# A change to a kernel

A Trainium2 kernel in raw Bass. Each change is traced through the code before it is run; then its result is given, and at the end why.

## The inputs

From the reference program:

~~~python
D_MODEL = 1024
BATCH = 1
SEQ = 256
DEPTH = 2
CHUNK = 64
Q_BLOCK = 128
PLE_DIM = 256
MLA_HEADS = 4
MLA_NOPE = 64
MLA_ROPE = 32
MLA_V = 64
MLA_Q_RANK = 192
MLA_KV_RANK = 128
ROPE_THETA = 10000.0
DIFF_HEADS = 4
DIFF_QK = 64
DIFF_V = 2 * DIFF_QK
SB_HEADS = 4
SB_D = 64
REL_BUCKETS = 32
REL_MAX_DIST = 128
N_EXPERTS = 16
N_GROUPS = 4
EXPERTS_PER_GROUP = N_EXPERTS // N_GROUPS
TOP_K = 2
D_EXPERT = 512
MLA_IN = MLA_Q_RANK + MLA_KV_RANK + MLA_ROPE
DIFF_IN = 2 * DIFF_HEADS * 2 * DIFF_QK + DIFF_HEADS * DIFF_V
SB_IN = 3 * SB_HEADS * SB_D
D_IN = MLA_IN + DIFF_IN + SB_IN
D_MIX = MLA_HEADS * MLA_V + DIFF_HEADS * DIFF_V + SB_HEADS * SB_D
DEEPNORM_ALPHA = (2 * DEPTH) ** 0.25
DEEPNORM_BETA = (8 * DEPTH) ** -0.25
EPS = 1e-5
NEG_INF = -1e30
N_META = 16
GRID_W = 64
BLOCK = 128
FRONT_PAD = BLOCK - N_META
EPS_2 = 1e-6
D_FF = 4 * D_MODEL
A_HEADS = 4
A_DK = 128
A_DV = 128
A_CHUNK = 64
A_CONV = 5
A_QKW = A_HEADS * A_DK
A_VW = A_HEADS * A_DV
B_HEADS = 8
B_KV = 2
def setup_inputs(seed=0):
    out = dict(first_inputs(seed))
    for name, value in second_inputs(seed + 1).items():
        if name != "x":
            out[name + "_2"] = value
    return out
def setup_inputs(seed=0):
    import zlib
    import numpy as np
    out = dict(_drawn_inputs(seed))
    spreads = {}
    factors = {'mla_q_norm': 8.0,
     'mla_kv_norm': 4.355,
     'attn_norm_g_2': 3.746,
     'a_out_norm_g_2': 6.909,
     'b_q_norm_g_2': 8.0,
     'b_k_norm_g_2': 8.0,
     'b_sink_2': 8.0,
     'c_q_norm_g_2': 8.0,
     'c_k_norm_g_2': 8.0}
    for name, (base, spread) in spreads.items():
        noise = np.random.default_rng([zlib.crc32(name.encode()), seed]).standard_normal(out[name].shape)
        drawn = base * np.exp(spread * noise) if base else spread * noise
        out[name] = __import__('jax').numpy.asarray(drawn.astype(out[name].dtype))
    for name, factor in factors.items():
        out[name] = (out[name] * factor).astype(out[name].dtype)
    return out
~~~

## The kernel

This version passes the check below. Parts that the changes do not touch are left out, as marked.

~~~python
import concourse.bass as bass
from concourse import mybir
from contextlib import ExitStack
import numpy as np
import math
F32 = mybir.dt.float32
F32R = mybir.dt.float32r
I32 = mybir.dt.int32
ALU = mybir.AluOpType
ACT = mybir.ActivationFunctionType
AX = mybir.AxisListType
P = 128
DM = 1024
KC = DM // P
S = 256
NT = S // P
# ... lines 17 to 20 left out
EPS = 1e-5
ALPHA = float((2 * DEPTH) ** 0.25)
MLA_H, MLA_NOPE, MLA_ROPE, MLA_V, MLA_QR, MLA_KVR = 4, 64, 32, 64, 192, 128
# ... lines 24 to 26 left out
DIFF_H, DIFF_QK, DIFF_V = 4, 64, 128
# ... lines 28 to 50 left out
N_META, GRID_W, LEVELS = 16, 64, 7
NT2 = NT + 1
LT = S + N_META
EPS2 = 1e-6
D_FF = 4 * DM
A_H, A_D, A_CONV = 4, 128, 5
A_W = A_H * A_D
NA = 3 * A_H
B_H, B_KV, B_HD, B_WIN = 8, 2, 64, 128
B_QW, B_KVW = B_H * B_HD, B_KV * B_HD
C_H, C_KV, C_HD = 8, 2, 128
C_QW, C_KVW = C_H * C_HD, C_KV * C_HD
GRP = 4
CONV_IN = LT + A_CONV - 1
BA = 4 * A_H
KVB = BA + 2 * B_KVW
TOKP = NT2 * P
def rows(t):
    return P if t < NT else N_META
# ... lines 70 to 97 left out
        half, blk = r >> lev & 1, r >> (lev + 1)
# ... lines 99 to 101 left out
    cut = n
# ... lines 103 to 122 left out
SLOT_W = 4096
def program(nc, A, out):
    ctx = ExitStack()
    with ctx:
        def sb(name, n, dt=F32):
            return ctx.enter_context(nc.sbuf_tensor(name, [P, n], dt))
        def sem(name):
            return ctx.enter_context(nc.semaphore(name))
        def sb_pair(name, n):
            at = (nc.sbuf_base + 31) // 32 * 32
            return sb(name, n), nc.alloc_sbuf_tensor_at(name + "_r", [P, n], F32R, offset=at)
        ps = ctx.enter_context(nc.psum_tensor("ps", [P, 8, 512], F32))
        ring, ring_r = sb_pair("ring", NSLOT * SLOT_W)
        consts = sb("consts", CONST1)
        h_t = sb("h", 3 * DM)
        hT_t, hT_r = sb_pair("hT", KC * 272)
        y_t, y_r = sb_pair("y", NT * DM)
# ... lines 140 to 149 stand in the diff
        def C(name):
# ... lines 151 to 159 left out
        bias = bias_t[:, :].rearrange("p (h w) -> p h w", h=DIFF_H)
# ... lines 161 to 163 left out
        def view(a, n, of=arena, **kw):
            v = of[:, a:a + n]
            if kw:
                pat = kw.pop("pat")
                v = v.rearrange(pat, **kw)
            return v
# ... lines 170 to 213 left out
        def tiny(n):
            a = free[0]
            free[0] += n
            return small[:, a:a + n]
        posq_i, rope_n = tiny(NT), tiny(2 * NT * HALF)
        posq = tiny(NT)
        ang = tiny(2 * NT * HALF)
# ... lines 221 to 230 stand in the diff
        posk_i = view(10816, S)
        posk = view(10816 + S, S)
        rel = view(10816 + 2 * S, 384)
# ... lines 234 to 241 left out
        g_sub = prm[:, MLA_QR + MLA_KVR:MLA_QR + MLA_KVR + DIFF_V]
# ... lines 243 to 252 left out
        qkvF = view(3312, NA * TOKP, pat="p (c s) -> p c s", c=NA)
        tz = view(7920, NT2 * A_W, pat="p (t n) -> p t n", t=NT2)
        tqb = view(9456, NT2 * B_QW, pat="p (t n) -> p t n", t=NT2)
        tkvb = view(10992, NT2 * KVB, pat="p (t n) -> p t n", t=NT2)
        cacc = view(11808, 8 * LT, pat="p (c s) -> p c s", c=8)
# ... lines 258 to 264 stand in the diff
            v = ring[:, WORK2 + a:WORK2 + a + n]
            if kw:
                v = v.rearrange(kw.pop("pat"), **kw)
            return v
        def heads(v):
            return v.rearrange("p (h d) -> p h d", h=4)
# ... lines 271 to 274 left out
        X_ = [heads(work(7168 + d * 2048, 512)) for d in range(2)]
        BT = [heads(work(7680 + d * 2048, 512)) for d in range(2)]
        state = [heads(work(10240 + d * 512, 512)) for d in range(2)]
        resid = [heads(work(11264 + d * 512, 512)) for d in range(2)]
# ... lines 279 to 284 stand in the diff
        w_pT = work(3584, 3 * 512, pat="p (b h q) -> p b h q", b=3, h=4)
        cq = view(0, NT * C_QW, pat="p (t n) -> p t n", t=NT)
        ckv = view(2048, NT2 * 2 * C_KVW, pat="p (t n) -> p t n", t=NT2)
        cqr = view(3584, NT * C_QW, pat="p (t n) -> p t n", t=NT)
        ckr = view(5632, NT2 * C_KVW, pat="p (t n) -> p t n", t=NT2)
# ... lines 290 to 319 left out
        ss2, rstd2, tA, tB = tiny2(32), tiny2(32), tiny2(32), tiny2(32)
        beta_t, g_t, sp_t, neg_a = tiny2(24), tiny2(24), tiny2(24), tiny2(8)
        gcl, egc, edec, egl = tiny2(48), tiny2(24), tiny2(24), tiny2(24)
        mx2, nm2, sm2, rs2, sk2 = tiny2(24), tiny2(24), tiny2(24), tiny2(24), tiny2(24)
        gqs = tiny2(P)
        eps2 = tiny2(1)
        beta3 = beta_t.rearrange("p (t c) -> p t c", t=NT2)
        g3 = g_t.rearrange("p (t c) -> p t c", t=NT2)
        sp3 = sp_t.rearrange("p (t c) -> p t c", t=NT2)
# ... lines 329 to 334 left out
        p_alog, p_dt, p_ag, p_bq, p_bk, p_sink, p_cq, p_ck = (row_par(n) for n in (8, 8, A_D, B_HD, B_HD, 8, C_HD, C_HD))
# ... lines 336 to 339 left out
        ab_mm, ab_ev = sem("ab_mm"), sem("ab_ev")
        conv_done, conv_act, sq_ready = sem("conv_done"), sem("conv_act"), sem("sq_ready")
        l2_mm, l2_root, l2_done = sem("l2_mm"), sem("l2_root"), sem("l2_done")
        tok_mm, tok_ev = sem("tok_mm"), sem("tok_ev")
        qn_ready, qT2_mm, qT2_ev = sem("qn_ready"), sem("qT2_mm"), sem("qT2_ev")
        s2_mm, s2_ready, s2_exp = sem("s2_mm"), sem("s2_ready"), sem("s2_exp")
        pT2_mm, pT2_ev, o2_mm, o2_ev = sem("pT2_mm"), sem("pT2_ev"), sem("o2_mm"), sem("o2_ev")
        decay_dve, decay_act, gc_mm = (sem(n) for n in ("decay_dve", "decay_act", "gc_mm"))
# ... lines 348 to 357 left out
        c_mm, c_ev = sem("c_mm"), sem("c_ev")
# ... lines 359 to 398 left out
        out_done = sem("out_done")
# ... lines 400 to 409 stand in the diff
        SCAN = [(s, d, ((2, 0, 1), (1, 0, 2))[d][s]) for s in range(3) for d in range(2)]
        def last_level(t, lev):
            return lev == (3 if t == 2 else LEVELS - 1)
        ATT = [[(t, g) for t in range(NT2) for g in range(B_KV)], [(t, g) for t in range(NT) for g in range(C_KV)]]
# ... lines 414 to 458 left out
        def _(sp):
# ... lines 460 to 537 left out
            for L in range(DEPTH):
# ... lines 539 to 548 left out
                else:
                    sp.wait_ge(f2_mm, 8 * 8)
                    ff_load(L, 0, 1, 0)
# ... lines 552 to 558 stand in the diff
                with sp.Fori(1, FF_TURNS) as i:
# ... lines 560 to 564 left out
                if L == 0:
                    sp.wait_ge(f1_mm, 4 * 7)
                    sp.dma_start(slot(0, KC), cols_of("w_qkv_c", C_QW, 2 * C_KVW)).then_inc(slot_full[0], 16)
# ... lines 568 to 572 left out
        def _(pool):
# ... lines 574 to 576 left out
        def _(pe):
            def mm(o, lhsT, rhs, a, z):
                return pe.matmul(o, lhsT, rhs, start=a, stop=z)
# ... lines 580 to 836 left out
            def attend(which, q, k, v, probs, pTs, kvw, tile_rows):
                steps, base = ATT[which], ATT_BASE[which]
                def score(i):
                    t, g = steps[i]
                    if i > 0:
                        pe.wait_ge(s2_ready, base + i)
                    for hd in range(GRP):
                        ins = mm(ps[0:tile_rows(t), hd, 0:LT], q(t, g, hd), k(g), True, True)
                    ins.then_inc(s2_mm, 1)
                score(0)
                for i, (t, g) in enumerate(steps):
                    r = tile_rows(t)
                    if i + 1 < len(steps):
                        score(i + 1)
                    pe.wait_ge(s2_exp, base + i + 1)
                    for b in range(NT2):
                        for hd in range(GRP):
                            ins = pe.transpose(ps[0:rows(b), 4 + b, hd * P:hd * P + r], probs[i % 2][0:r, hd, cols(b)], ident[0:r, 0:r])
                    ins.then_inc(pT2_mm, 1)
                    pe.wait_ge(pT2_ev, base + i + 1)
                    if i > 0:
                        pe.wait_ge(o2_ev, base + i)
                    for hd in range(GRP):
                        for b in range(NT2):
                            ins = mm(ps[0:r, 7, hd * kvw:(hd + 1) * kvw], pTs[0:rows(b), b, hd, 0:r], v(b, g), b == 0, b == NT2 - 1)
                    ins.then_inc(o2_mm, 1)
            normed_T(0, 0)
            for i, (s, j, t, n) in enumerate(AB_GROUPS):
                if i == 0 or AB_GROUPS[i - 1][0] != s:
                    pe.wait_ge(slot_full[s], ab_full[s])
                if i >= 4:
                    pe.wait_ge(ab_ev, i - 3)
                b = 4 + i % 4
                w = ring[:, s * SLOT_W:s * SLOT_W + KC * (KVB if s == 5 else 512)].rearrange("p (k n) -> p k n", k=KC)
                for k in range(KC):
                    if j is None:
                        ins = mm(ps[0:rows(t), b, 0:n], uT[:, k, cols(t)], w[:, k, 0:n], k == 0, k == KC - 1)
# ... lines 874 to 881 stand in the diff
                ins = pe.transpose(ps[:, 3, cols(t)], tkvb[0:rows(t), t, BA:BA + B_KVW], ident[0:rows(t), 0:rows(t)])
                ins.then_inc(qT2_mm, 1)
# ... lines 884 to 896 stand in the diff
            for t in range(NT2):
                for part in range(2):
# ... lines 899 to 901 left out
                    for hd in range(A_H):
# ... lines 903 to 908 stand in the diff
            mm(ps[:, 0, 24:48], ones[:, :], g_t, True, True).then_inc(gc_mm, 1)
            pe.wait_ge(decay_dve, 3)
# ... lines 911 to 1063 left out
        def _(act):
            chain = [0]
            def link(ins):
                ins.then_inc(act_chain, 1)
                chain[0] += 1
                act.wait_ge(act_chain, chain[0])
# ... lines 1070 to 1227 left out
            act.dma_start(bias_t[:, 0:CONST.shape[1] - CONST2], A["consts"][:, CONST2:]).then_inc(const2_load, 16)
# ... lines 1229 to 1231 left out
            act.dma_start(h[0:N_META, NT, :], A["meta"]).then_inc(const2_load, 16)
            def squares(n):
                for t in range(NT2):
                    link(act.activation(sq_junk, h[:, t, :], ACT.Square, scale=DM ** -0.5, accum_out=ss2[:, t:t + 1]))
                act.activation(tA[:, 0:1], ss2[:, 0:1], ACT.Copy).then_inc(sq_done, 1)
            def to_yT(n, tiles):
                for t in range(tiles):
                    for half in range(2 if t < NT else 1):
# ... lines 1240 to 1242 left out
                            ins = copy(uT[:, 4 * half:4 * half + 4, cols(t)], ps[:, 2 * t + half, :].rearrange("p (c s) -> p c s", c=4))
# ... lines 1244 to 1250 stand in the diff
                    r = tile_rows(t)
                    act.wait_ge(s2_ready, base + i + 1)
                    if which == 0:
                        act.activation(sk2[0:r, 4 * i:4 * i + 4], sk2[0:r, 4 * i:4 * i + 4], ACT.Exp)
                    for hd in range(GRP):
                        c = 4 * i + hd
                        ins = act.activation(probs[i % 2][0:r, hd, :], probs[i % 2][0:r, hd, :], ACT.Exp,
                                             bias=nm2[0:r, c:c + 1], accum_out=sm2[0:r, c:c + 1])
                    ins.then_inc(s2_exp, 1)
                exps(0)
                for i, (t, g) in enumerate(steps):
                    r = tile_rows(t)
                    if i + 1 < len(steps):
                        exps(i + 1)
                    act.wait_ge(pT2_mm, base + i + 1)
# ... lines 1266 to 1271 stand in the diff
                if i == 0:
# ... lines 1273 to 1275 left out
                if j is not None:
                    e = A_CONV // 2
                    copy(xc[:, 4 * s + j, e:e + N_META], ps[:, b, S:LT])
                    ins = copy(xc[:, 4 * s + j, e + N_META:e + LT], ps[:, b, 0:S])
                else:
# ... lines 1281 to 1312 stand in the diff
            act.activation(edec, edec, ACT.Exp).then_inc(decay_act, 1)
            step = 0
            for ti, t in enumerate((2, 0, 1)):
                for d in range(2):
                    act.wait_ge(dec_arg, 2 * ti + d + 1)
                    act.activation(T_[d], T_[d], ACT.Exp).then_inc(dec_exp, 1)
                for d in range(2):
                    act.wait_ge(t_mm, 2 * ti + d + 1)
                    copy(T_[d], heads(ps[:, 6 + d, :])).then_inc(t_ev, 1)
                for lev in range(1, 4 if t == 2 else LEVELS):
                    for d in range(2):
                        act.wait_ge(x_mm, step + 1)
                        copy(X_[d], heads(ps[:, 2 + d, :])).then_inc(x_ev, 1)
                        step += 1
            act.activation(tz, tz, ACT.Silu).then_inc(z_silu, 1)
# ... lines 1328 to 1362 left out
            for i, (s, t, c0) in enumerate(C_GROUPS):
                act.wait_ge(c_mm, i + 1)
                dst = cq[:, t, c0:c0 + 512] if s else ckv[0:rows(t), t, :]
# ... lines 1366 to 1371 left out
            for g in range(C_KV):
                copy(cKT[:, g, :], ps[:, 4 + g, 0:LT]).then_inc(qT2_ev, 1)
# ... lines 1374 to 1377 left out
        def _(dve):
            chain = [0]
            def link(ins):
                ins.then_inc(dve_chain, 1)
                chain[0] += 1
                dve.wait_ge(dve_chain, chain[0])
            def tt(o, a, b, op):
                return dve.tensor_tensor(o, a, b, op)
            def ts(o, a, s1, s2, op0, op1=ALU.bypass):
                return dve.tensor_scalar(o, a, s1, s2, op0, op1)
# ... lines 1388 to 1400 stand in the diff
            dve.tensor_copy(posq, posq_i.bitcast(I32)).then_inc(dve_chain, 1)
            chain[0] += 1
            link(dve.tensor_copy(posk, posk_i.bitcast(I32)))
# ... lines 1404 to 1415 left out
            ts(ang, ang, -PI_IN, PI_IN, ALU.max, ALU.min).then_inc(ang_ready, 1)
# ... lines 1417 to 1425 left out
            with dve.Fori(0, NEDGE // 2) as e:
                for d in range(2):
                    a, _ = CAT["t5_edge"]
# ... lines 1429 to 1435 left out
            for l in range(DEPTH):
# ... lines 1437 to 1442 left out
                dve.tensor_copy(rope_m[:, 64:66], lam).then_inc(lam_ready, 1)
                dve.wait_ge(u_ev, NU * l + 2)
                lat_q, lat_k = u1[:, :, 0:MLA_QR], u1[:, :, MLA_QR:MLA_QR + MLA_KVR]
# ... lines 1446 to 1453 stand in the diff
                    if t == 0:
# ... lines 1455 to 1503 left out
                for t in range(NT):
# ... lines 1505 to 1513 left out
                    ts(nm[:, 8 * t:8 * t + 8], mx[:, 8 * t:8 * t + 8], -1.0, None, ALU.mult).then_inc(s_ready, 1)
# ... lines 1515 to 1523 left out
                for t in range(NT):
                    dve.wait_ge(o_mm, 4 * l + 3 + t)
                    o = y[:, t, 256:768].rearrange("p (h d) -> p h d", h=DIFF_H)
# ... lines 1527 to 1537 stand in the diff
                dve.wait_ge(z_log, l + 1)
                stt(zt, zm, 0.0, zt, ALU.max, ALU.add).then_inc(z_sp, 1)
                dve.wait_ge(z_sum, l + 1)
                tt(zm, zm, ps[:, 4:8, 0:384], ALU.subtract).then_inc(z_arg, 1)
                def layer_norm(n, add):
                    dve.wait_ge(ln_load, 32 * (n + 1))
                    for t in range(NT):
                        for half in range(2):
                            c = slice(half * 512, half * 512 + 512)
# ... lines 1547 to 1556 stand in the diff
                    dve.wait_ge(ln_done, 2 * (n + 1))
                    dve.tensor_copy(rope_m[:, 0:1], h[:, 0, 0:1]).then_inc(ln_used, 1)
# ... lines 1559 to 1692 left out
            def normed(n, g_, split=False):
# ... lines 1694 to 1698 left out
                for t in range(NT2):
                    for half in range(2 if t < NT else 1):
# ... lines 1701 to 1704 left out
                        shape = [P, 4, P] if t < NT else [P, KC, N_META]
                        tt(uT[:, k, cols(t)], src, g_[:, k].unsqueeze(2).to_broadcast(shape), ALU.mult).then_inc(uT_full if split else uT_ev, 1)
                if split:
                    for i, (k, c) in enumerate(UT_PIECES):
                        dve.wait_ge(uT_hi_ev, 5 * (n // 2) + i + 1)
                        tt(uT_lo[:, k, c], uT[:, k, c], uT_hi[:, k, c].bitcast(F32), ALU.subtract).then_inc(uT_ev, 1)
            def add_tiles(tiles, wait, bank):
                for half in range(2):
                    for t in range(tiles):
                        wait(half, t)
# ... lines 1715 to 1721 stand in the diff
                    r = tile_rows(t)
                    c = slice(4 * i, 4 * i + 4)
                    dve.wait_ge(s2_mm, base + i + 1)
                    if i >= 2:
                        dve.wait_ge(pT2_mm, base + i - 1)
                    if which == 0:
                        for hd in range(GRP):
                            slope = 2.0 ** (-8.0 * (4 * g + hd + 1) / B_H)
                            ins = stt(probs[i % 2][0:r, hd, :], C(f"neg_dist{t}")[0:r, :], slope, ps[0:r, hd, 0:LT], ALU.mult, ALU.add)
                        link(ins)
                        link(dve.tensor_reduce(mx2[0:r, c], probs[i % 2][0:r, :, :], AX.X, ALU.max))
                        link(tt(mx2[0:r, c], mx2[0:r, c], p_sink[0:r, 4 * g:4 * g + 4], ALU.max))
                        link(tt(sk2[0:r, c], p_sink[0:r, 4 * g:4 * g + 4], mx2[0:r, c], ALU.subtract))
                    else:
                        link(dve.tensor_copy(probs[i % 2][0:r, :, :], ps[0:r, 0:4, 0:LT]))
                        link(dve.tensor_reduce(mx2[0:r, c], probs[i % 2][0:r, :, :], AX.X, ALU.max))
                    ts(nm2[0:r, c], mx2[0:r, c], -1.0, None, ALU.mult).then_inc(s2_ready, 1)
                masked(0)
                for i, (t, g) in enumerate(steps):
                    if i + 1 < len(steps):
                        masked(i + 1)
                    r = tile_rows(t)
                    c = slice(4 * i, 4 * i + 4)
                    dve.wait_ge(s2_exp, base + i + 1)
                    if which == 0:
                        link(tt(sm2[0:r, c], sm2[0:r, c], sk2[0:r, c], ALU.add))
                    link(dve.reciprocal(rs2[0:r, c], sm2[0:r, c]))
                    dve.wait_ge(o2_mm, base + i + 1)
# ... lines 1750 to 1772 stand in the diff
            dve.memset(xc[:, :, CONV_IN - 2:CONV_IN], 0.0)
            dve.memset(qkvF[:, :, LT:TOKP], 0.0)
            dve.memset(tz[:, NT, :], 0.0)
            dve.memset(tqb[:, NT, :], 0.0)
# ... lines 1777 to 1806 stand in the diff
                link(ts(a, xc[:, c, 0:LT], conv_w[:, c, 0:1], None, ALU.mult))
                for j in range(1, A_CONV):
                    ins = stt(a, xc[:, c, j:j + LT], conv_w[:, c, j:j + 1], a, ALU.mult, ALU.add)
# ... lines 1810 to 1835 stand in the diff
            step = 0
            shape4 = [P, A_H, P]
            incl = [C("tri_le").unsqueeze(1).to_broadcast(shape4), C("tri_ge").unsqueeze(1).to_broadcast(shape4)]
# ... lines 1839 to 1842 left out
            for ti, t in enumerate((2, 0, 1)):
                for d in range(2):
                    c = slice(t * 8 + d * 4, t * 8 + d * 4 + 4)
                    link(tt(BT[d], incl[d], g_t[:, c].unsqueeze(2).to_broadcast(shape4), ALU.mult))
                    tt(X_[d], eye, beta_t[:, c].unsqueeze(2).to_broadcast(shape4), ALU.mult).then_inc(row_in, 1)
# ... lines 1848 to 1876 left out
            for i, (s, d, t) in enumerate(SCAN):
# ... lines 1878 to 1881 left out
                if s > 0:
# ... lines 1883 to 1885 left out
                    tt(resid[d], resid[d], bc(beta_t), ALU.mult).then_inc(r_ready, 1)
                    link(tt(BT[d], heads(ps[:, 2 + d, :]), bc(egc), ALU.mult))
                    link(tt(O, O, BT[d], ALU.add))
                else:
                    tt(resid[d], vtok[:, t, :, :], bc(beta_t), ALU.mult).then_inc(r_ready, 1)
                if s < 2:
# ... lines 1892 to 1894 left out
                    dve.tensor_copy(tB[:, 0:1], kdec[d][:, 0, 0:1]).then_inc(kdec_ready, 1)
# ... lines 1896 to 1899 left out
                if s == 0:
                    dve.tensor_copy(state[d], heads(ps[:, d, :])).then_inc(st_ready, 1)
# ... lines 1902 to 1911 stand in the diff
                n = FF_N[L]
                normed(2 * L + 1, mlp_g[:, L, :], split=True)
                if L == 0:
                    dve.memset(tA[:, 0:1], 0.0).then_inc(f2_ev, KC)
                    dve.memset(tA[:, 1:2], 0.0).then_inc(f1_relu, 4)
                    dve.memset(tA[:, 2:3], 0.0).then_inc(f1_ev, 8)
                link(dve.memset(accT, 0.0))
                def low_part(U, n, d, q):
                    dve.wait_ge(hi_ready, U + 1)
                    tt(ff_unit(ring_r, d, q), ff_unit(ring, d, q), ff_hi[n % HI_BUFS].bitcast(F32), ALU.subtract).then_inc(lo_ready, 1)
                def squares_of_relu(j, d):
# ... lines 1923 to 1926 left out
                    tt(fh_lo[d][:, :, 0:FF_N[L]], fh[d][:, :, 0:FF_N[L]], fh_hi[d][:, :, 0:FF_N[L]].bitcast(F32), ALU.subtract).then_inc(f1_ev, 4)
# ... lines 1928 to 1949 left out
            def add_tiles_back(L):
                for t in range(FF_TILES[L]):
                    for half in range(2):
                        dve.wait_ge(back_mm, 6 * L + 2 * t + half + 1)
                        c = slice(half * 512, half * 512 + 512)
                        r = rows(t)
                        tt(h[0:r, t, c], h[0:r, t, c], ps[0:r, 2 * t + half, :], ALU.add).then_inc(h_ready, 1)
# ... lines 1957 to 1963 stand in the diff
                xe = x.rearrange("p h (d two) -> p h d two", two=2)
# ... lines 1965 to 1982 stand in the diff
# ... lines 1983 to 2023 left out
~~~

## The check

Each version is built for the chip and then run in the instruction-level simulator with its race detector on. The run must end, and the outputs must be finite and agree with the reference within bounds. A version can fail by a data race, a semaphore race, a deadlock, NaN or inf, wrong values, a read of memory that it has not written, or a refusal by the build. The simulator fills memory that was never written with NaN and refuses most reads of bytes that still belong to an earlier tile.

## Change 1, to the kernel above

~~~diff
--- before.py
+++ after.py
@@ -140,10 +140,10 @@
         ln_par = sb("ln_par", 2 * DM)
         bias_t = sb("bias", DIFF_H * 384)
         arena_at = (nc.sbuf_base + 31) // 32 * 32
-        arena, arena_r = sb_pair("arena", 14000)
+        arena, arena_r = sb_pair("arena", 13984)
         FF_HI = 10880
         ff_hi_r = nc.alloc_sbuf_tensor_at("ff_hi_r", [P, 2 * UNIT], F32R, offset=arena_at + 4 * FF_HI)
-        small = sb("small", 760)
+        small = sb("small", 770)
         prm = sb("prm", MLA_QR + MLA_KVR + DIFF_V + 4 * DIFF_QK)
         ones = sb("ones", P)
         small2 = sb("small2", 671)
@@ -221,10 +221,10 @@
         rope_cs = tiny(2 * NT * HALF)
         rope_m = tiny(128)
         k_rot = tiny(NT * MLA_ROPE)
-        ssq, rstd, rs_a, rs_xh = tiny(4), tiny(4), tiny(4), tiny(4)
+        ssq, rstd, rs_a = tiny(8), tiny(8), tiny(8)
         mx, nm, sm, rs = tiny(16), tiny(16), tiny(16), tiny(16)
         lam, lam_e = tiny(2), tiny(2)
-        bn6, mv2 = tiny(12), tiny(2)
+        bn6, mv2 = tiny(12), tiny(2 * NT)
         scores, sel = tiny(NT * NE), tiny(NT * NE)
         r6, gs, gm1, gf, gl = tiny(NT * NG * 6), tiny(NT * NG), tiny(NT), tiny(NT * NG), tiny(NT)
         gate_t = tiny(NT * NE)
@@ -258,7 +258,6 @@
         ktok = view(0, NT2 * A_W, pat="p (t h d) -> p t h d", t=NT2, h=A_H)
         vtok = view(1536, NT2 * A_W, pat="p (t h d) -> p t h d", t=NT2, h=A_H)
         yb = tqb
-        sq_w = cacc.rearrange("p c s -> p (c s)")[:, 0:B_QW]
         qp = y_t[:, 0:NT2 * B_QW].rearrange("p (t n) -> p t n", t=NT2)
         WORK2 = 2 * SLOT_W
         def work(a, n, **kw):
@@ -279,6 +278,7 @@
         vnew = [heads(work(12288 + d * 512, 512)) for d in range(2)]
         kdec = [heads(work(13312 + d * 512, 512)) for d in range(2)]
         oacc = work(14336, NT2 * A_W, pat="p (t n) -> p t n", t=NT2)
+        sq_w = work(2 * SLOT_W, NT2 * (B_QW + B_KVW), pat="p (h d) -> p h d", d=B_HD)
         qpT = work(0, 4 * LT, pat="p (h s) -> p h s", h=4)
         kpT = work(1088, LT)
         w_prob = [work(1408 + i * 1088, 4 * LT, pat="p (h w) -> p h w", h=4) for i in range(2)]
@@ -400,10 +400,10 @@
         MOE_TURNS = NE // 2
         FF_TURNS = D_FF // 512 // 2
         AB_GROUPS = [(s, j, None, P) for s in range(3) for j in range(4)] \
-            + [(s, None, t, n) for s, n in ((3, A_W), (4, B_QW), (5, KVB)) for t in range(NT2)]
+            + [(s, None, t, n) for s, n in ((5, KVB), (4, B_QW), (3, A_W)) for t in range(NT2)]
         NAB = len(AB_GROUPS)
         AB_LAST = [max(i for i, g in enumerate(AB_GROUPS) if g[0] == s) + 1 for s in range(6)]
-        C_GROUPS = [(4, t, 0) for t in range(NT)] + [(5, t, 512) for t in range(NT)] + [(0, t, C_QW) for t in range(NT2)]
+        C_GROUPS = [(4 + half, t, 512 * half) for t in range(NT) for half in range(2)] + [(0, t, C_QW) for t in range(NT2)]
         NCG = len(C_GROUPS)
         UNITS = [(t, d) for t in (2, 0, 1) for d in range(2)]
         LEVEL_STEPS = [(t, lev, d) for t in (2, 0, 1) for lev in range(1, 4 if t == 2 else LEVELS) for d in range(2)]
@@ -552,7 +552,7 @@
                     ff_load(L, 1, 0, 1)
                     ff_load(L, 1, 1, 1)
                     for half in range(2):
-                        sp.wait_ge(c_mm, NT * (half + 1))
+                        sp.wait_ge(c_mm, 2 * NT - 1 + half)
                         sp.dma_start(slot(4 + half, KC), cols_of("w_out_c", half * 512, 512)).then_inc(slot_full[4 + half], 16)
                     sp.wait_ge(c_mm, NCG)
                     ff_load(L, 0, 0, 0)
@@ -874,8 +874,14 @@
                     else:
                         ins = mm(ps[:, b, 0:LT], w[:, k, j * P:(j + 1) * P], uT[:, k, :], k == 0, k == KC - 1)
                 ins.then_inc(ab_mm, 1)
+            for c in range(2 * A_H):
+                pe.wait_ge(sq_ready, c + 1)
+                if c >= 4:
+                    pe.wait_ge(l2_root, c - 3)
+                mm(ps[:, c % 4, 0:LT], ones[:, :], cacc[:, c, :], True, True).then_inc(l2_mm, 1)
             pe.wait_ge(ab_ev, NAB)
             pe.wait_ge(qn_ready, 1)
+            pe.wait_ge(l2_root, 2 * A_H)
             for t in range(NT2):
                 for hp in range(4):
                     ins = pe.transpose(ps[:, t, hp * P:hp * P + rows(t)], qp[0:rows(t), t, hp * P:(hp + 1) * P], ident[0:rows(t), 0:rows(t)])
@@ -884,13 +890,6 @@
             pe.wait_ge(qT2_ev, 4)
             attend(0, lambda t, g, hd: qpT[64 * g:64 * g + 64, hd, cols(t)], lambda g: kpT[64 * g:64 * g + 64, :],
                    lambda b, g: tkvb[0:rows(b), b, BA + B_KVW + g * B_HD:BA + B_KVW + (g + 1) * B_HD], w_prob, w_pT, B_HD, rows)
-            for c in range(2 * A_H):
-                pe.wait_ge(sq_ready, c + 1)
-                if c >= 4:
-                    pe.wait_ge(l2_root, c - 3)
-                elif c == 0:
-                    pe.wait_ge(s2_ready, len(ATT[0]))
-                mm(ps[:, c % 4, 0:LT], ones[:, :], cacc[:, c, :], True, True).then_inc(l2_mm, 1)
             pe.wait_ge(l2_done, 2 * A_H)
             pe.wait_ge(pT2_ev, len(ATT[0]))
             pe.wait_ge(o2_ev, len(ATT[0]))
@@ -903,6 +902,7 @@
                         ins = pe.transpose(ps[:, 4 + n % 4, hd * P:(hd + 1) * P], qkvF[:, (1 + part) * A_H + hd, t * P:(t + 1) * P], ident)
                     ins.then_inc(tok_mm, 1)
             pe.wait_ge(decay_dve, 2)
+            pe.wait_ge(s2_ready, len(ATT[0]))
             for t in range(NT2):
                 for d in range(2):
                     mm(ps[:, 0, t * 8 + d * 4:t * 8 + d * 4 + 4], C("tri_le" if d == 0 else "tri_ge"), g3[:, t, d * 4:d * 4 + 4], True, True)
@@ -1244,7 +1244,7 @@
                         else:
                             ins = copy(uT[:, :, cols(t)], ps[:, 4, 0:KC * N_META].rearrange("p (c s) -> p c s", c=KC))
                         ins.then_inc(yT_ev, 1)
-            def attend(which, probs, pTs, tile_rows):
+            def attend(which, probs, pTs, tile_rows, between=None):
                 steps, base = ATT[which], ATT_BASE[which]
                 def exps(i):
                     t, g = steps[i]
@@ -1266,6 +1266,8 @@
                     for b in range(NT2):
                         ins = copy(pTs[0:rows(b), b, :, 0:r], heads(ps[0:rows(b), 4 + b, :])[:, :, 0:r])
                     ins.then_inc(pT2_ev, 1)
+                    if between:
+                        between(i)
             act.wait_ge(const2_load, 80)
             squares(0)
             for i, (s, j, t, n) in enumerate(AB_GROUPS):
@@ -1281,32 +1283,39 @@
                     dst = {3: tz, 4: tqb, 5: tkvb}[s]
                     ins = copy(dst[0:rows(t), t, 0:n], ps[0:rows(t), b, 0:n])
                 ins.then_inc(ab_ev, 1)
+                c = i - 2
+                if 0 <= c < NA:
+                    act.wait_ge(conv_done, c + 1)
+                    act.activation(qkvF[:, c, 0:S], cacc[:, c % 8, N_META:LT], ACT.Silu)
+                    act.activation(qkvF[:, c, S:LT], cacc[:, c % 8, 0:N_META], ACT.Silu).then_inc(conv_act, 1)
+                c -= NA
+                if c == 0:
+                    act.wait_ge(conv_act, NA)
+                if 0 <= c < 2 * A_H:
+                    act.activation(cacc[:, c, :], qkvF[:, c, 0:LT], ACT.Square).then_inc(sq_ready, 1)
+            for c in range(NAB - 2 - NA, 2 * A_H):
+                act.activation(cacc[:, c, :], qkvF[:, c, 0:LT], ACT.Square).then_inc(sq_ready, 1)
+            for c in range(2 * A_H):
+                act.wait_ge(l2_mm, c + 1)
+                act.activation(cacc[:, c, :], ps[:, c % 4, 0:LT], ACT.Sqrt, bias=eps2).then_inc(l2_root, 1)
             act.wait_ge(qT2_mm, 3)
             for t in range(NT2):
                 copy(qpT[:, :, cols(t)], heads(ps[:, t, :])[:, :, 0:rows(t)]).then_inc(qT2_ev, 1)
             copy(kpT, ps[:, 3, 0:LT]).then_inc(qT2_ev, 1)
-            attend(0, w_prob, w_pT, rows)
-            for c in range(NA):
-                act.wait_ge(conv_done, c + 1)
-                act.activation(qkvF[:, c, 0:S], cacc[:, c % 8, N_META:LT], ACT.Silu)
-                act.activation(qkvF[:, c, S:LT], cacc[:, c % 8, 0:N_META], ACT.Silu).then_inc(conv_act, 1)
-            act.wait_ge(conv_act, NA)
-            for c in range(2 * A_H):
-                act.activation(cacc[:, c, :], qkvF[:, c, 0:LT], ACT.Square).then_inc(sq_ready, 1)
-            for c in range(2 * A_H):
-                act.wait_ge(l2_mm, c + 1)
-                act.activation(cacc[:, c, :], ps[:, c % 4, 0:LT], ACT.Sqrt, bias=eps2).then_inc(l2_root, 1)
+            def decays(i):
+                if i == 1:
+                    act.wait_ge(decay_dve, 1)
+                    for t in range(NT2):
+                        r = rows(t)
+                        act.activation(beta3[0:r, t, :], tkvb[0:r, t, 0:8], ACT.Sigmoid)
+                    link(act.activation(neg_a, p_alog, ACT.Exp))
+                    link(act.activation(tA[:, 0:24], sp_t, ACT.Abs))
+                    link(act.activation(tA[:, 0:24], tA[:, 0:24], ACT.Exp, scale=-1.0))
+                    act.activation(tA[:, 0:24], tA[:, 0:24], ACT.Ln, bias=1.0).then_inc(decay_act, 1)
+            attend(0, w_prob, w_pT, rows, decays)
             for n in range(6):
                 act.wait_ge(tok_mm, n + 1)
                 copy((ktok, vtok)[n % 2][:, n // 2, :, :], heads(ps[:, 4 + n % 4, :])).then_inc(tok_ev, 1)
-            act.wait_ge(decay_dve, 1)
-            for t in range(NT2):
-                r = rows(t)
-                act.activation(beta3[0:r, t, :], tkvb[0:r, t, 0:8], ACT.Sigmoid)
-            link(act.activation(neg_a, p_alog, ACT.Exp))
-            link(act.activation(tA[:, 0:24], sp_t, ACT.Abs))
-            link(act.activation(tA[:, 0:24], tA[:, 0:24], ACT.Exp, scale=-1.0))
-            act.activation(tA[:, 0:24], tA[:, 0:24], ACT.Ln, bias=1.0).then_inc(decay_act, 1)
             act.wait_ge(decay_dve, 3)
             act.activation(egc, gcl[:, 0:24], ACT.Exp)
             act.activation(egl, gcl[:, 24:48], ACT.Exp)
@@ -1388,13 +1397,13 @@
             def stt(o, a, s, b, op0, op1, acc=None):
                 return dve.scalar_tensor_tensor(o, a, s, b, op0, op1, accum_out=acc)
             def rsqrt(o, x, n):
-                a, xh = rs_a[:, 0:n], rs_xh[:, 0:n]
+                newton(o, x, rs_a[:, 0:n])
+            def newton(o, x, a):
                 link(ts(o.bitcast(I32), x.bitcast(I32), 1, None, ALU.logical_shift_right))
                 link(ts(o.bitcast(I32), o.bitcast(I32), -1.0, float(0x5F3759DF), ALU.mult, ALU.add))
-                link(ts(xh, x, -0.5, None, ALU.mult))
-                for _ in range(4):
-                    link(tt(a, o, o, ALU.mult))
-                    link(tt(a, a, xh, ALU.mult))
+                for _ in range(3):
+                    link(stt(a, o, -0.5, x, ALU.mult, ALU.mult))
+                    link(tt(a, a, o, ALU.mult))
                     link(stt(o, a, 1.5, o, ALU.add, ALU.mult))
             dve.wait_ge(const_load, 16)
             dve.wait_ge(pos_load, 48)
@@ -1446,8 +1455,8 @@
                 for t in range(NT):
                     link(stt(cqn[:, t, :], lat_q[:, t, :], 1.0 / MLA_QR, lat_q[:, t, :], ALU.mult, ALU.mult, ssq[:, t:t + 1]))
                     link(stt(ckn[:, t, :], lat_k[:, t, :], 1.0 / MLA_KVR, lat_k[:, t, :], ALU.mult, ALU.mult, ssq[:, 2 + t:3 + t]))
-                link(ts(ssq, ssq, EPS, None, ALU.add))
-                rsqrt(rstd, ssq, 4)
+                link(ts(ssq[:, 0:4], ssq[:, 0:4], EPS, None, ALU.add))
+                rsqrt(rstd[:, 0:4], ssq[:, 0:4], 4)
                 for t in range(NT):
                     link(stt(cqn[:, t, :], lat_q[:, t, :], rstd[:, t:t + 1], g_qn, ALU.mult, ALU.mult))
                     ins = stt(ckn[:, t, :], lat_k[:, t, :], rstd[:, 2 + t:3 + t], g_kvn, ALU.mult, ALU.mult)
@@ -1527,11 +1536,16 @@
                     dve.tensor_copy(o.rearrange("p h d -> p (h d)"), ps[:, 4 + t, :]).then_inc(o_ev, 1)
                     dve.wait_ge(o_ev, 4 * l + 3 + t)
                     for hd in range(DIFF_H):
-                        link(stt(rope_m, o[:, hd, :], 1.0 / DIFF_V, o[:, hd, :], ALU.mult, ALU.mult, ssq[:, hd:hd + 1]))
-                    link(ts(ssq, ssq, EPS, None, ALU.add))
-                    rsqrt(rstd, ssq, 4)
+                        i = 4 * t + hd
+                        link(stt(rope_m, o[:, hd, :], 1.0 / DIFF_V, o[:, hd, :], ALU.mult, ALU.mult, ssq[:, i:i + 1]))
+                link(ts(ssq, ssq, EPS, None, ALU.add))
+                rsqrt(rstd, ssq, 8)
+                for t in range(NT):
+                    o = y[:, t, 256:768].rearrange("p (h d) -> p h d", h=DIFF_H)
                     for hd in range(DIFF_H):
-                        link(stt(o[:, hd, :], o[:, hd, :], rstd[:, hd:hd + 1], g_sub, ALU.mult, ALU.mult))
+                        i = 4 * t + hd
+                        ins = stt(o[:, hd, :], o[:, hd, :], rstd[:, i:i + 1], g_sub, ALU.mult, ALU.mult)
+                link(ins)
                 dve.tensor_copy(rope_m[:, 0:1], rstd[:, 0:1]).then_inc(prm_used, 1)
                 dve.wait_ge(z_mm, l + 1)
                 tt(zm, ps[:, 0:4, 0:384], C("sb_mask").unsqueeze(1).to_broadcast([P, SB_H, 384]), ALU.add).then_inc(z_ready, 1)
@@ -1547,10 +1561,11 @@
                             link(stt(h[:, t, c], h[:, t, c], ALPHA, add(t, half), ALU.mult, ALU.add))
                         for half in range(2):
                             link(dve.bn_stats(bn6[:, 6 * half:6 * half + 6], h[:, t, half * 512:half * 512 + 512]))
-                        link(dve.bn_aggr(mv2, bn6))
-                        link(ts(ssq[:, 0:1], mv2[:, 1:2], EPS, None, ALU.add))
-                        rsqrt(rstd[:, 0:1], ssq[:, 0:1], 1)
-                        link(ts(h[:, t, :], h[:, t, :], mv2[:, 0:1], rstd[:, 0:1], ALU.subtract, ALU.mult))
+                        link(dve.bn_aggr(mv2[:, 2 * t:2 * t + 2], bn6))
+                    link(ts(ssq[:, 0:NT], mv2.rearrange("p (t k) -> p t k", k=2)[:, :, 1], EPS, None, ALU.add))
+                    rsqrt(rstd[:, 0:NT], ssq[:, 0:NT], NT)
+                    for t in range(NT):
+                        link(ts(h[:, t, :], h[:, t, :], mv2[:, 2 * t:2 * t + 1], rstd[:, t:t + 1], ALU.subtract, ALU.mult))
                         link(tt(h[:, t, :], h[:, t, :], ln_g, ALU.mult))
                         ins = tt(h[:, t, :], h[:, t, :], ln_b, ALU.add)
                         ins.then_inc(ln_done, 1)
@@ -1715,7 +1730,7 @@
                         c = slice(half * 512, half * 512 + 512)
                         r = rows(t)
                         tt(h[0:r, t, c], h[0:r, t, c], ps[0:r, bank(half, t), :], ALU.add).then_inc(h_ready, 1)
-            def attend(which, probs, dst, kvw, tile_rows):
+            def attend(which, probs, dst, kvw, tile_rows, between=None):
                 steps, base = ATT[which], ATT_BASE[which]
                 def masked(i):
                     t, g = steps[i]
@@ -1750,23 +1765,25 @@
                     o = dst[0:r, t, 4 * g * kvw:4 * (g + 1) * kvw].rearrange("p (h d) -> p h d", h=GRP)
                     tt(o, ps[0:r, 7, 0:4 * kvw].rearrange("p (h d) -> p h d", h=GRP),
                        rs2[0:r, c].unsqueeze(2).to_broadcast([r, GRP, kvw]), ALU.mult).then_inc(o2_ev, 1)
+                    if between:
+                        between(i)
             def rsqrt2(o, x, n):
-                a, xh = tA[:, 0:n], tB[:, 0:n]
-                link(ts(o.bitcast(I32), x.bitcast(I32), 1, None, ALU.logical_shift_right))
-                link(ts(o.bitcast(I32), o.bitcast(I32), -1.0, float(0x5F3759DF), ALU.mult, ALU.add))
-                link(ts(xh, x, -0.5, None, ALU.mult))
-                for _ in range(4):
-                    link(tt(a, o, o, ALU.mult))
-                    link(tt(a, a, xh, ALU.mult))
-                    link(stt(o, a, 1.5, o, ALU.add, ALU.mult))
-            def head_norm(o, x, g_, junk, n, d, r, ss, rst):
-                shape = [r, n, d]
-                link(tt(junk, x, x, ALU.mult))
-                link(dve.tensor_reduce(ss[0:r, :], junk, AX.X, ALU.add))
-                link(ts(ss, ss, 1.0 / d, EPS2, ALU.mult, ALU.add))
-                rsqrt2(rst, ss, n)
-                link(tt(x, x, rst[0:r, :].unsqueeze(2).to_broadcast(shape), ALU.mult))
-                link(tt(o, x, g_[0:r, :].unsqueeze(1).to_broadcast(shape), ALU.mult))
+                newton(o, x, tA[:, 0:n])
+            def head_norms(items):
+                c = 0
+                for o, x, g_, junk, r in items:
+                    for hd in range(x.shape[1]):
+                        ins = stt(junk[:, hd, :], x[:, hd, :], 1.0 / x.shape[2], x[:, hd, :], ALU.mult, ALU.mult, ss2[0:r, c:c + 1])
+                        c += 1
+                link(ins)
+                link(ts(ss2[:, 0:c], ss2[:, 0:c], EPS2, None, ALU.add))
+                rsqrt2(rstd2[:, 0:c], ss2[:, 0:c], c)
+                c = 0
+                for o, x, g_, junk, r in items:
+                    for hd in range(x.shape[1]):
+                        ins = stt(o[:, hd, :], x[:, hd, :], rstd2[0:r, c:c + 1], g_[0:r, :], ALU.mult, ALU.mult)
+                        c += 1
+                link(ins)
             dve.wait_ge(const2_load, 80)
             normed(0, attn_g[:, 0, :])
             dve.memset(xc[:, :, 0:2], 0.0)
@@ -1777,30 +1794,8 @@
             dve.memset(ss2, 1.0)
             link(dve.memset(tkvb[:, NT, :], 0.0))
             dve.memset(small2[:, free2[0]:free2[0] + 1], 0.0).then_inc(pad_zero, 1)
-            dve.wait_ge(ab_ev, NAB)
-            link(ts(gqs[:, 0:B_HD], p_bq, B_HD ** -0.5, None, ALU.mult))
-            for t in range(NT2):
-                x = tqb[:, t, :].rearrange("p (h d) -> p h d", d=B_HD)
-                junk = sq_w.rearrange("p (h d) -> p h d", d=B_HD)
-                link(tt(junk, x, x, ALU.mult))
-                link(dve.tensor_reduce(ss2[:, 0:8], junk, AX.X, ALU.add))
-                x = tkvb[:, t, BA:BA + B_KVW].rearrange("p (h d) -> p h d", d=B_HD)
-                link(tt(junk[:, 0:2, :], x, x, ALU.mult))
-                link(dve.tensor_reduce(ss2[:, 8:10], junk[:, 0:2, :], AX.X, ALU.add))
-                link(ts(ss2[:, 0:10], ss2[:, 0:10], 1.0 / B_HD, EPS2, ALU.mult, ALU.add))
-                rsqrt2(rstd2[:, 0:10], ss2[:, 0:10], 10)
-                x2 = tkvb[:, t, BA:BA + B_KVW].rearrange("p (h d) -> p h d", d=B_HD)
-                link(tt(x2, x2, rstd2[:, 8:10].unsqueeze(2).to_broadcast([P, 2, B_HD]), ALU.mult))
-                link(tt(x2, x2, p_bk.unsqueeze(1).to_broadcast([P, 2, B_HD]), ALU.mult))
-                x = tqb[:, t, :].rearrange("p (h d) -> p h d", d=B_HD)
-                link(tt(x, x, rstd2[:, 0:8].unsqueeze(2).to_broadcast([P, B_H, B_HD]), ALU.mult))
-                for g in range(B_KV):
-                    o = qp[:, t, :].rearrange("p (h g d) -> p h g d", g=B_KV, d=B_HD)[:, :, g, :]
-                    ins = tt(o, x[:, 4 * g:4 * g + 4, :], gqs[:, 0:B_HD].unsqueeze(1).to_broadcast([P, 4, B_HD]), ALU.mult)
-                    link(ins)
-            dve.tensor_copy(tA[:, 0:1], rstd2[:, 0:1]).then_inc(qn_ready, 1)
-            attend(0, w_prob, yb, B_HD, rows)
             for c in range(NA):
+                dve.wait_ge(ab_ev, c + 1)
                 if c >= 8:
                     dve.wait_ge(conv_act, c - 7)
                 a = cacc[:, c % 8, :]
@@ -1810,26 +1805,42 @@
                     if j < A_CONV - 1:
                         link(ins)
                 ins.then_inc(conv_done, 1)
-            link(dve.memset(beta_t, 0.0))
-            link(dve.memset(g_t, 0.0))
-            link(dve.memset(sp_t, 0.0))
+            dve.wait_ge(ab_ev, 4 * 3 + 2 * NT2)
+            link(ts(gqs[:, 0:B_HD], p_bq, B_HD ** -0.5, None, ALU.mult))
+            w_q, w_k = [], []
             for t in range(NT2):
-                r = rows(t)
-                ins = tt(sp3[0:r, t, :], tkvb[0:r, t, 8:16], p_dt[0:r, :], ALU.add)
-                link(ins)
-            dve.tensor_copy(tB[:, 0:1], sp_t[:, 0:1]).then_inc(decay_dve, 1)
-            for c in range(2 * A_H):
-                dve.wait_ge(l2_root, c + 1)
-                link(dve.reciprocal(cacc[:, c, :], cacc[:, c, :]))
-                stt(qkvF[:, c, 0:LT], qkvF[:, c, 0:LT], A_D ** -0.5 if c < A_H else 1.0, cacc[:, c, :], ALU.mult, ALU.mult).then_inc(l2_done, 1)
-            dve.wait_ge(decay_act, 1)
-            link(stt(tA[:, 0:24], sp_t, 0.0, tA[:, 0:24], ALU.max, ALU.add))
-            link(ts(neg_a, neg_a, -1.0, None, ALU.mult))
-            for t in range(NT2):
-                r = rows(t)
-                ins = tt(g3[0:r, t, :], tA[0:r, 8 * t:8 * t + 8], neg_a[0:r, :], ALU.mult)
-                link(ins)
-            dve.tensor_copy(tB[:, 0:1], g_t[:, 0:1]).then_inc(decay_dve, 1)
+                x = tqb[:, t, :].rearrange("p (g h d) -> p g h d", g=B_KV, d=B_HD)
+                o = qp[:, t, :].rearrange("p (h g d) -> p g h d", g=B_KV, d=B_HD)
+                for g in range(B_KV):
+                    w_q.append((o[:, g], x[:, g], gqs[:, 0:B_HD], sq_w[:, 8 * t + 4 * g:8 * t + 4 * g + 4, :], P))
+                x = tkvb[:, t, BA:BA + B_KVW].rearrange("p (h d) -> p h d", d=B_HD)
+                w_k.append((x, x, p_bk, sq_w[:, 8 * NT2 + 2 * t:8 * NT2 + 2 * t + 2, :], P))
+            head_norms(w_q + w_k)
+            dve.tensor_copy(tA[:, 0:1], rstd2[:, 0:1]).then_inc(qn_ready, 1)
+            def delta_inputs(i):
+                if i == 0:
+                    link(dve.memset(beta_t, 0.0))
+                    link(dve.memset(g_t, 0.0))
+                    link(dve.memset(sp_t, 0.0))
+                    for t in range(NT2):
+                        r = rows(t)
+                        ins = tt(sp3[0:r, t, :], tkvb[0:r, t, 8:16], p_dt[0:r, :], ALU.add)
+                        link(ins)
+                    dve.tensor_copy(tB[:, 0:1], sp_t[:, 0:1]).then_inc(decay_dve, 1)
+                for c in range(2 * i, min(2 * i + 2, 2 * A_H)):
+                    dve.wait_ge(l2_root, c + 1)
+                    link(dve.reciprocal(cacc[:, c, :], cacc[:, c, :]))
+                    stt(qkvF[:, c, 0:LT], qkvF[:, c, 0:LT], A_D ** -0.5 if c < A_H else 1.0, cacc[:, c, :], ALU.mult, ALU.mult).then_inc(l2_done, 1)
+                if i == 2:
+                    dve.wait_ge(decay_act, 1)
+                    link(stt(tA[:, 0:24], sp_t, 0.0, tA[:, 0:24], ALU.max, ALU.add))
+                    link(ts(neg_a, neg_a, -1.0, None, ALU.mult))
+                    for t in range(NT2):
+                        r = rows(t)
+                        ins = tt(g3[0:r, t, :], tA[0:r, 8 * t:8 * t + 8], neg_a[0:r, :], ALU.mult)
+                        link(ins)
+                    dve.tensor_copy(tB[:, 0:1], g_t[:, 0:1]).then_inc(decay_dve, 1)
+            attend(0, w_prob, yb, B_HD, rows, delta_inputs)
             dve.wait_ge(gc_mm, 1)
             link(dve.tensor_copy(gcl, ps[:, 0, 0:48]))
             tt(edec, gcl[:, 24:48], gcl[:, 0:24], ALU.subtract).then_inc(decay_dve, 1)
@@ -1902,10 +1913,10 @@
                 elif s == 1:
                     tt(state[d], state[d], heads(ps[:, d, :]), ALU.add).then_inc(st_ready, 1)
             dve.wait_ge(z_silu, 1)
+            head_norms([(heads(oacc[:, t, :]), heads(oacc[:, t, :]), p_ag, (BT[0], BT[1], X_[0])[t], P) for t in range(NT2)])
             for t in range(NT2):
-                x = heads(oacc[:, t, :])
-                head_norm(x, x, p_ag, BT[0], A_H, A_D, P, ss2[:, 0:4], rstd2[:, 0:4])
-                link(tt(oacc[:, t, :], oacc[:, t, :], tz[:, t, :], ALU.mult))
+                ins = tt(oacc[:, t, :], oacc[:, t, :], tz[:, t, :], ALU.mult)
+            link(ins)
             dve.tensor_copy(tB[:, 0:1], oacc[:, 0, 0:1]).then_inc(mix2_ready, 1)
             add_tiles(NT2, lambda half, t: dve.wait_ge(wo_mm, 3 * half + t + 1), lambda half, t: 3 * half + t)
             def feed_forward(L):
@@ -1957,7 +1968,6 @@
             feed_forward(0)
             normed(2, attn_g[:, 1, :])
             link(ts(gqs, p_cq, C_HD ** -0.5, None, ALU.mult))
-            dve.wait_ge(c_ev, NCG)
             cos_a = C("ax_cos").rearrange("p (t d) -> p t d", t=NT2)
             sin_a = C("ax_sin").rearrange("p (t d) -> p t d", t=NT2)
             def axial(o, x, t, n, r):
@@ -1965,18 +1975,16 @@
                 oe = o.rearrange("p h (d two) -> p h d two", two=2)
                 c, s = (a[0:r, t, :].unsqueeze(1).to_broadcast([r, n, 64]) for a in (cos_a, sin_a))
                 link(rotate(oe[:, :, :, 0], oe[:, :, :, 1], xe[:, :, :, 0], xe[:, :, :, 1], c, s, crt[0:r, 0:n, :]))
-            junk = view(3584, C_QW, pat="p (h d) -> p h d", d=C_HD)
-            for t in range(NT):
-                x = cq[:, t, :].rearrange("p (h d) -> p h d", d=C_HD)
-                o = cqr[:, t, :].rearrange("p (h d) -> p h d", d=C_HD)
-                head_norm(x, x, gqs, o, C_H, C_HD, P, ss2[:, 0:8], rstd2[:, 0:8])
+            c_q = [(cqr[:, t, :].rearrange("p (h d) -> p h d", d=C_HD), cq[:, t, :].rearrange("p (h d) -> p h d", d=C_HD)) for t in range(NT)]
+            c_k = [tuple(v[0:rows(t), t, 0:C_KVW].rearrange("p (h d) -> p h d", d=C_HD) for v in (ckr, ckv)) for t in range(NT2)]
+            dve.wait_ge(c_ev, 2 * NT)
+            head_norms([(x, x, gqs, o, P) for o, x in c_q])
+            for t, (o, x) in enumerate(c_q):
                 axial(o, x, t, C_H, P)
-            for t in range(NT2):
-                r = rows(t)
-                x = ckv[0:r, t, 0:C_KVW].rearrange("p (h d) -> p h d", d=C_HD)
-                o = ckr[0:r, t, :].rearrange("p (h d) -> p h d", d=C_HD)
-                head_norm(x, x, p_ck, o, C_KV, C_HD, r, ss2[:, 0:2], rstd2[:, 0:2])
-                axial(o, x, t, C_KV, r)
+            dve.wait_ge(c_ev, NCG)
+            head_norms([(x, x, p_ck, o, rows(t)) for t, (o, x) in enumerate(c_k)])
+            for t, (o, x) in enumerate(c_k):
+                axial(o, x, t, C_KV, rows(t))
             dve.tensor_copy(tA[:, 0:1], rstd2[:, 0:1]).then_inc(qn_ready, 1)
             attend(1, c_prob, cq, C_HD, rows)
             add_tiles(NT, lambda half, t: dve.wait_ge(wo_mm, 6 + 2 * half + t + 1), lambda half, t: 3 * half + t)
~~~

### Trace

1. Hunks in order.
 - Arena 14000→13984, small 760→770; ssq/rstd/rs_a become 8 wide, rs_xh goes, mv2 becomes 4 wide.
 - sq_w moves from cacc to the ring.
 - AB_GROUPS order becomes s=0,1,2,5,4,3; C_GROUPS alternates slots 4/5; SP waits on c_mm change.
 - PE: the l2 matmuls (banks 0-3) move before attention; an s2_ready wait is added before the bank 0 decay matmuls.
 - ACT: Silu and Square move into the group loop; Sqrt goes before attention; decays become a callback.
 - DVE: shorter Newton loop, batched norms, conv before the q/k norms, delta_inputs as a callback, c_ev wait split.

2. Small space. ssq, rstd, rs_a and rs_xh took 16 and three of 8 take 24, so +8; mv2 adds 2. That is +10, which matches 770. In the arena cacc ends at 11808 + 8*272 = 13984, exactly the new size. 13984*4 = 55936 is a multiple of 32. The extents of the left-out views and of UNIT are not printed, so nothing rests on them.

3. Does sq_w overwrite live weights? `work(2 * SLOT_W, ...)` is ring 8192+8192 = 16384, the start of slot 4, for 3*640 = 1920 words. Groups: i=0..11 conv, 12..14 s=5, 15..17 s=4, 18..20 s=3. DVE waits `ab_ev, 4 * 3 + 2 * NT2` = 18, and ACT's 18th increment follows ab_mm 18, so slot 4's last matmul (i=17) is complete. Slot 3's matmuls still run, but sq_w ends at 18304, inside slot 4. tqb and tkvb are also both evacuated at 18. The junk write is ordered.

4. Conv pipeline. DVE conv c waits ab_ev c+1. ACT at i increments ab_ev to i+1, then waits conv_done i-1 for c=i-2. At i=2 it needs conv_done 1, which needs ab_ev 1. At i=10, c=8 needs conv 8, which needs conv_act 1 and ab_ev 9; both exist. At i=13, c=11 is the last Silu. At i=14, `act.wait_ge(conv_act, NA)` is met by ACT's own 12, then Square 0. At i=20, Square 6. The tail range is (21-2-12, 8) = 7 only. All eight Squares happen once. Square 0 overwrites cacc[0], last read by Silu 8, already drained by that wait. The xc edge memsets are before the conv on DVE, with a link after them; their columns are disjoint from ACT's.

5. l2 on PE. c=0..3 wait sq_ready only, c=4..7 wait l2_root c-3, so bank c%4 has been read. ACT's Sqrt c waits l2_mm c+1, so cacc[c] is no longer read when overwritten. PE then needs l2_root 8 before transposing q/k into banks 0-3; ACT reaches 8 without needing PE's later work. qn_ready comes from DVE, which needs only ab_ev 18. No cycle exists here.

6. Slots for attention scratch: w_pT is work 3584..5120, reaching into slot 3, now used last. ACT writes it only after evacuating all 21 groups, so slot 3's matmuls are complete. w_prob ends at work 3584, in slot 2, finished at group 11.

7. Callbacks. There are 6 steps. DVE delta_inputs(0) gives decay_dve 1 and handles c=0,1; i=1 gives 2,3; i=2 gives 4,5; i=3 gives 6,7; i=4 and 5 are empty ranges. ACT decays(1) waits decay_dve 1 after its step 1 copies. DVE gets to delta_inputs(0) from o2_mm 1, which needs pT2_ev 1, issued by ACT earlier. DVE delta_inputs(2) waits decay_act 1 after o2_mm 3; that in turn needs pT2_ev 3, which ACT issues after decays(1). ACT's exps(2) needs s2_ready 3, given by masked(2) in DVE step 1. All edges point backward.

8. Is tA shared during this? DVE writes tA for qn_ready before decay_dve 1, ACT writes it after that wait, and DVE next uses it after decay_act 1. The attention code uses mx2, nm2, sm2, rs2, sk2 only. beta_t's memset is linked before the decay_dve increment. Sigmoid reads tkvb columns 0:8; the norm writes BA onward.

9. Removed PE wait `elif c == 0: pe.wait_ge(s2_ready, ...)`. Attention scores now precede bank 0's decay matmuls. The added `pe.wait_ge(s2_ready, len(ATT[0]))` = 6 orders DVE's last score reads in banks 0-3. Banks 4-7 keep pT2_ev 6 and o2_ev 6. The Trainium skill's PSUM page makes any two engines on one bank and quadrant a collision, and these waits keep them apart.

10. head_norms. Columns: 6*4 + 3*2 = 30 of 32; oacc 12; c_q 16; c_k 6. `scalar_tensor_tensor` with a sum output is already used for the latent norms. The scale 1/d inside gives the mean, then EPS2 is added. Query layout: o is "(h g d) -> p g h d", so head 4g+h lands at h*2+g, as before. Padding rows of tqb and tkvb are zero, hence rsqrt(1e-6), finite. For c_k with 16 rows, other ss2 rows hold older positive values. The oacc junk BT[0], BT[1], X_[0] are 512 words each and disjoint; the last output reads on DVE come after the scan matmuls. The SP loads into slots 3 and 4 around then are left out and cannot be settled.

11. Newton: a = (-0.5*o)*x, a *= o, o = (a+1.5)*o, the same step. Three rounds from the magic seed reach roughly fp32 accuracy. rs_a holds 8, the largest n.

12. Layer norm: mv2[:, 2t:2t+2] keeps both tiles, and bn6 reuse is linked. `[:, :, 1]` gives [P, 2], matching ssq[:, 0:NT]. The diff-head norm fills all 8 ssq columns before rsqrt(…, 8); ln_done is still 2 per norm.

13. C groups: (4,0),(5,0),(4,1),(5,1), then three of slot 0. Slot 4's last matmul is c_mm 3 = 2*NT-1, slot 5's is 4; SP waits exactly these. DVE waits c_ev 4 for cq, then 7 for ckv. cqr (3584..5632) is disjoint from ckv (2048..3584), which ACT may still write. PE's slot waits for this list are left out.

14. Weighing: no printed line leads to a race, cycle or bad value. The riskiest new access is sq_w on slot 4, closed by the ab_ev 18 wait together with the new group order; next is bank 0, closed by the added s2_ready wait. The forecast is a pass, with the left-out SP loads as residual risk.

Verdict before the run: it passes the check (chance of passing: 82 in 100).

### Result

The version passed the check.

## Why change 1 passed

A near version deadlocked:

~~~text
DeadlockException: Deadlock detected!
simulate(): machine quiescent with 29 timeline(s) still parked — deadlock:
  core 0 I-11511: parked on SemWait { wait: SyncWait { sync_type: semaphore, id: 119, ant_name: Some("s2_mm"), wait_mode: sem_ge_imm, wait_value: Some(1), wait_reg: None }, receive_overhead_ns: 7 }
  core 0 I-12892: parked on SemWait { wait: SyncWait { sync_type: semaphore, id: 96, ant_name: Some("barrier_Pool_Activation_PE_DVE_SP_gather"), wait_mode: sem_ge_imm, wait_value: Some(4), wait_reg: None }, receive_overhead_ns: 8 }
[cut]
~~~

From that version to this one:

~~~diff
--- before.py
+++ after.py
@@ -1294,4 +1294,6 @@
                 if 0 <= c < 2 * A_H:
                     act.activation(cacc[:, c, :], qkvF[:, c, 0:LT], ACT.Square).then_inc(sq_ready, 1)
+            for c in range(NAB - 2 - NA, 2 * A_H):
+                act.activation(cacc[:, c, :], qkvF[:, c, 0:LT], ACT.Square).then_inc(sq_ready, 1)
             for c in range(2 * A_H):
                 act.wait_ge(l2_mm, c + 1)
~~~

The place where this most easily breaks is the count of `sq_ready`. The Squares now ride in the group loop at `c = i - 2`, then `c -= NA`. NAB is 12 + 9 = 21, so i ends at 20 and c ends at 20 - 2 - 12 = 6. The loop issues Squares 0 to 6, seven increments. PE asks for eight: `pe.wait_ge(sq_ready, c + 1)` with c = 7.

The line that keeps it right is `for c in range(NAB - 2 - NA, 2 * A_H):`, which is range(7, 8) and issues Square 7.

The near version lacks that loop. `sq_ready` then stops at 7, so PE stays at its wait for 8, and ACT stays at `act.wait_ge(l2_mm, c + 1)` for 8. PE never reaches the transposes or `score(0)`, so `s2_mm` never rises. The message's I-11511, parked on `s2_mm` for value 1, is likely DVE in `masked(0)`. The PE and ACT waits are not among the printed entries. The deciding rule comes from the code: a wait on a rising count needs that many increments issued. The debugging page likewise lists an unsatisfiable set of semaphore waits as a cause of hangs.

On a chip. No chip run of this version is shown, and a pass in the simulator leaves that open.

The trace in hindsight. The forecast was right. Step 4 decided it: "At i=20, Square 6. The tail range is (21-2-12, 8) = 7 only" is exact, and step 5 followed the resulting eight roots to PE. Step 14 nevertheless ranked `sq_w` and bank 0 as the riskiest places and did not name the tail loop.

Step 5 has one false phrase: DVE "needs only ab_ev 18". Before the q/k norms DVE also runs `dve.wait_ge(conv_act, c - 7)`, up to 4 at c = 11. ACT gives the fourth `conv_act` at i = 5, well before its 18th `ab_ev`, so no cycle follows.

Steps 10, 13 and 14 left the SP loads or PE slot waits open as unprinted; the pass settles them for the simulator only.

To carry over. When per-item work is moved into another loop at an offset, compute the last index that loop reaches and check that the remainder is issued too, and not behind a wait that needs the full count.
